# A change to a kernel

A Trainium2 kernel in Tile. Each change is traced through the code before it is run; then its result is given, and at the end why.

## The inputs

From the reference program:

~~~python
D_MODEL = 1024
BATCH = 1
SEQ = 512
DEPTH = 1
CHUNK = 64
D_MLSTM = D_MODEL // 2
D_POOL = D_MODEL - D_MLSTM
N_HEADS = 4
HEAD_DIM = D_MLSTM // N_HEADS
CONV_WIDTH = 4
POOL_WINDOWS = (2, 4, 8, 16)
N_POOL_GROUPS = len(POOL_WINDOWS)
POOL_GROUP_DIM = D_POOL // N_POOL_GROUPS
N_EXPERT_GROUPS = 4
EXPERTS_PER_GROUP = 8
N_EXPERTS = N_EXPERT_GROUPS * EXPERTS_PER_GROUP
TOP_K = 2
D_EXPERT = D_MODEL // 2
MOE_BLOCK = 128
EPS = 1e-6
COL_U = 0
COL_V = COL_U + D_MLSTM
COL_O = COL_V + D_MLSTM
COL_I = COL_O + D_MLSTM
COL_F = COL_I + N_HEADS
COL_P = COL_F + N_HEADS
IN_COLS = COL_P + D_POOL
DEPTH_2 = 2
N_A = DEPTH_2 // 2
N_B = DEPTH_2 - N_A
CHUNK_2 = 128
D_GATE = D_MODEL
N_GROUPS = 8
GROUP_DIM = D_GATE // N_GROUPS
N_HEADS_2 = 8
HEAD_DIM_2 = 64
V_DIM = 2 * HEAD_DIM_2
QK_WIDTH = N_HEADS_2 * 2 * HEAD_DIM_2
V_WIDTH = N_HEADS_2 * V_DIM
Q_BLOCK = 128
D_FF = int(math.ceil(8 * D_MODEL / 3 / 256) * 256)
_drawn_inputs = setup_inputs
def setup_inputs(seed=0):
    out = dict(first_inputs(seed))
    for name, value in second_inputs(seed + 1).items():
        if name != "x":
            out[name + "_2"] = value
    return out
def setup_inputs(seed=0):
    import zlib
    import numpy as np
    out = dict(_drawn_inputs(seed))
    spreads = {}
    factors = {'b_igate': 200.0,
     'b_router_group': 3.08,
     'b_router_expert': 2.745,
     'b_norm_2': 3.422,
     'b_lambda_2': 5.873,
     'b_subln_2': 3.441}
    for name, (base, spread) in spreads.items():
        noise = np.random.default_rng([zlib.crc32(name.encode()), seed]).standard_normal(out[name].shape)
        drawn = base * np.exp(spread * noise) if base else spread * noise
        out[name] = jnp.asarray(drawn.astype(out[name].dtype))
    for name, factor in factors.items():
        out[name] = (out[name] * factor).astype(out[name].dtype)
    return out
~~~

## The kernel

This version passes the check below. Parts that the changes do not touch are left out, as marked.

~~~python
import math
from contextlib import ExitStack
import numpy as np
import concourse.bass as bass
import concourse.bacc as bacc
import concourse.tile as tile
from concourse import mybir
from concourse.bass_utils import run_bass_kernel_spmd
F32 = mybir.dt.float32
F32R = mybir.dt.float32r
I32 = mybir.dt.int32
AF = mybir.ActivationFunctionType
OP = mybir.AluOpType
AX = mybir.AxisListType
S = 512
D = 1024
NT = 4
# ... lines 18 to 57 left out
def _consts():
    p = np.arange(128)
    parts = {
        "ident": np.eye(128),
# ... lines 62 to 96 left out
def layout(a):
# ... lines 98 to 139 left out
    for p in range(4):
        c = slice(p * 256, p * 256 + 256)
# ... lines 142 to 179 left out
class Stream:
    PAIRS = (("w0", "w1"), ("w2", "w3"))
    def __init__(self, K, order):
        self.K, self.order = K, order
        self.loaded = self.split = self.next = self.free = 0
# ... lines 185 to 188 left out
    def fill(self):
# ... lines 190 to 192 left out
        while self.loaded < self.stop:
# ... lines 194 to 198 left out
            t = self.K.sb(f"r{self.rturn}", [128, 2048])
            self.rturn += 1
            self.K.nc.sync.dma_start(t[:, :n], ap)
            self.raw[i] = t
            self.loaded += 1
    def _split(self, i, later=False):
        ap, n, kind, _, gain = self.order[i]
        K = self.K
# ... lines 207 to 209 left out
        hi, lo = K.sb(h, [128, 2048], F32R), K.sb(l, [128, 2048], F32R)
        raw = self.raw.pop(i)
        def piece(c, g):
            if g is None:
                K.act(hi[:, c], raw[:, c])
                K.tt(lo[:, c], raw[:, c], hi[:, c], OP.subtract)
            else:
                K.act(hi[:, c], raw[:, c], AF.Copy, scale=g)
                K.stt(lo[:, c], raw[:, c], g, hi[:, c], OP.mult, OP.subtract)
        if gain is not None:
            m, g = n // len(gain), lambda k: K.col(*gain[k])
# ... lines 221 to 223 left out
        self.rest = [lambda k=k: piece(slice(k * m, k * m + m), g(k)) for k in range(n // m)]
# ... lines 225 to 236 left out
    def get(self, later=False):
# ... lines 238 to 240 left out
        if later:
# ... lines 242 to 244 left out
            self.pair[i] = hi, lo = [self.K.sb(t, [128, 2048], F32R) for t in (h, l)]
            raw = self.raw.pop(i)
            self.K.act(hi[:, :n], raw[:, :n])
            self.rest = [lambda: self.K.tt(lo[:, :n], raw[:, :n], hi[:, :n], OP.subtract), lambda: self.done.add(i)]
            self.split = i + 1
# ... lines 250 to 252 left out
    def run(self, i=-1):
        while self.split < len(self.order):
            j, kind = self.split, self.order[self.split][2]
# ... lines 256 to 258 left out
            self.split += 1
        self.fill()
class Ring:
    PLACES = ("t0", "t1", "r1", "w2", "w3", "r0", "w0", "w1", "r2", "r3", "t2", "t3", ("a8", "a9"), ("a10", "a11"), ("a6", "a7"))
    def __init__(self, K):
        self.K, self.order, self.loaded, self.used, self.at, self.tiles = K, [], 0, 0, {}, {}
# ... lines 265 to 270 left out
    def fill(self, most=1000):
        K = self.K
        while self.loaded < min(most, len(self.order), self.used + len(self.PLACES)):
# ... lines 274 to 276 left out
            if p >= 30:
                src = K.ap["we"][FIRST[p - 30] * 6 + c]
            else:
                if p not in self.at:
                    self.at[p] = K.nc.sync.value_load(K.ordi[0:1, p:p + 1], min_val=0, max_val=6 * (NE - 1))
                src = K.ap["we"][bass.ds(self.at[p] + c, 1)].rearrange("o p c -> (o p) c")
            if isinstance(tags, str):
                t = K.sb(tags, [128, 2048])
                K.nc.sync.dma_start(t, src)
                self.tiles[i] = [t[:, k * 512:(k + 1) * 512] for k in range(4)]
            else:
                self.tiles[i] = []
                for h, tag in enumerate(tags):
                    t = K.sb(tag, [128, 1024])
                    K.nc.sync.dma_start(t, src[:, h * 1024:(h + 1) * 1024])
# ... lines 292 to 298 left out
class Pair:
    def __init__(self, *banks):
        self.banks = banks
    def __getitem__(self, i):
        return self.banks[i[1]][(i[0],) + tuple(i[2:])]
class Kern:
    def __init__(self, ctx, tc, ap, where):
        self.tc, self.nc, self.ap, self.where = tc, tc.nc, ap, where
        self.pool = ctx.enter_context(tc.tile_pool(name="sb", bufs=1))
        self.pp = ctx.enter_context(tc.tile_pool(name="ps", bufs=1, space=bass.MemoryType.PSUM))
        self.dr = ctx.enter_context(tc.tile_pool(name="dr", bufs=1, space=bass.MemoryType.DRAM))
# ... lines 310 to 314 left out
    def sb(self, tag, shape, dtype=F32, bufs=1):
        self.uid += 1
        return self.pool.tile(shape, dtype, name=f"{tag}_{self.uid}", tag=tag, bufs=bufs)
    def ps(self, i):
        return Pair(*[self.bank(2 + 2 * i + k) for k in range(2)])
    def bank(self, i):
        self.uid += 1
        return self.pp.tile([128, 512], F32, name=f"q{i}_{self.uid}", tag=f"q{i}", bufs=1)
    def banks4(self, i=None):
# ... lines 324 to 330 left out
        return [a[:, 0], a[:, 1], self.bank(0), self.bank(1)]
    def mm(self, out, l, r, start, stop):
        self.nc.tensor.matmul(out, lhsT=l, rhs=r, start=start, stop=stop)
    def mm3(self, out, l, r, start, stop):
        (lh, ll), (rh, rl) = l, r
        self.mm(out, lh, rh, start, False)
        self.mm(out, lh, rl, False, False)
        self.mm(out, ll, rh, False, stop)
    def act(self, out, in_, f=AF.Copy, **kw):
        return self.nc.scalar.activation(out, in_, f, **kw)
    def tt(self, out, a, b, op):
        return self.nc.vector.tensor_tensor(out=out, in0=a, in1=b, op=op)
# ... lines 343 to 354 left out
    def slot(self, i, shape, dtype=F32):
        return self.sb(f"a{i}", shape, dtype)
    def bc(self, ap, o, n):
        return bass.AP(tensor=ap.tensor, offset=ap.offset + o, ap=[[0, 128], [1, n]])
    def const(self, name):
        o, n = COFF[name]
        return self.cst[:, o:o + n]
# ... lines 362 to 383 left out
    def bcast_cols(self, out, cols, n):
        for i in range(n):
            self.nc.tensor.transpose(out[:, i * 128:(i + 1) * 128], cols[:, i:i + 1].to_broadcast([128, 128]),
                                     self.const("ident"))
    def stats_add(self, x, dt, tag="sqacc", scale=1.0):
# ... lines 389 to 391 left out
        else:
            t = self.sb("sqt", [128, S], bufs=2)
            self.act(t, x, AF.Square, scale=scale)
            self.tt(self.sq[tag], self.sq[tag], t, OP.add)
    def sums(self, out, tag="sqacc"):
        for t in range(NT):
            self.mm(out[:, t:t + 1], self.sq[tag][:, t * 128:(t + 1) * 128], self.const("ones")[:, :1], True, True)
    def rstd(self, bank, tag="sqacc"):
        self.sums(bank, tag)
        ms = self.sb("ms", [128, NT])
        self.ts(ms, bank[:, :NT], 1.0 / D, EPS, OP.mult, OP.add)
        return self.rsqrt(ms, NT, "rs")
    def rstd_last(self, b1, b2, between=lambda: None):
        for i, (q, b) in enumerate(((0, b1), (DT - 1, b2))):
            for t in range(NT):
                self.mm(b[:, t:t + 1], self.sq[q][:, t * 128:(t + 1) * 128], self.const("ones")[:, :1], True, True)
            if i == 0:
                m1 = self.sb("rf1", [128, NT])
                self.ts(m1, b[:, :NT], 1.0 / D, EPS, OP.mult, OP.add)
        between()
        ms = self.sb("ms", [128, NT])
        self.stt(ms, b2[:, :NT], 1.0 / D, m1, OP.mult, OP.add)
        return self.rsqrt(ms, NT, "rs")
    def square(self, d):
        t = self.sb("sqacc", [128, S]) if d == 0 else self.slot(9 + d % 4, [128, S]) if d % 4 in (1, 2) else self.sb("sqt", [128, S], bufs=2)
        self.act(t, self.xT[:, d], AF.Square)
# ... lines 418 to 422 left out
    def spread(self, bank, y):
        self.bcast_cols(bank, y, NT)
        r = self.sb("rstdB", [128, S])
        self.act(r, bank)
        return r
    def factor(self, f, at=None, rcol=None):
        half = self.half
        at = at or FACTOR_AT
        def steps():
# ... lines 432 to 435 left out
            bank = lambda: self.bank(0) if half == 0 else self.ps(0)[:, 0]
            y = self.rstd(bank())
# ... lines 438 to 441 left out
            f["r"] = self.spread(bank(), y)
        self.bg.append(steps())
    def split(self, hi, lo, x):
        self.act(hi, x)
        self.tt(lo, x, hi, OP.subtract)
# ... lines 447 to 460 left out
    def group(self, specs, acts, banks, weights_stationary=True, start=True, stop=True, done=None, ahead=None):
        for ci, kts in enumerate(specs):
# ... lines 463 to 468 left out
            for u, (i, o) in enumerate(units):
# ... lines 470 to 476 left out
                if weights_stationary:
                    c = slice(i * 512 + o * 128, i * 512 + o * 128 + 128)
                    self.mm3(banks[o], (wh[:, c], wl[:, c]), acts[kt], st, sp)
                else:
                    c, r = slice(o * 128, o * 128 + 128), slice(i * 512, i * 512 + 512)
# ... lines 482 to 485 left out
    def order(self):
        o = []
        def w(name, nraw=4, gain=None):
            k, i = self.where[name]
            o.append((self.ap[k][i], 2048 if k == "w2" else 1024, "split", nraw, gain))
        for j in range(8):
            o.append((self.ap["wa"][j], 932, "split", 2, None))
# ... lines 493 to 531 left out
    def load(self):
        nc, ap = self.nc, self.ap
        c1 = self.sb("E", [1, D], bufs=2)
# ... lines 535 to 541 left out
        self.xT = self.sb("xT", [128, DT, S])
        for q in range(4):
            nc.sync.dma_start(self.xT[:, 2 * q:2 * q + 2].rearrange("p a t -> p (a t)"), ap["x"][:, q * 1024:(q + 1) * 1024])
        self.ws = Stream(self, self.order())
        self.ada_n = [0, 0]
        self.ada_t = [self.sb(f"r{2 + i}", [128, 2, D]) for i in range(2)]
        self.ada_fill(2)
        self.ws.stop = 1
        self.ws.fill()
        self.ada_fill()
        self.ws.stop = self.ws.hold = self.wide
        self.ws.fill()
        self.small = self.sb("small", [128, NSMALL])
        self.gb = self.sb("gb", [4, 2])
        nc.gpsimd.dma_start(self.gb, ap["gb"])
        self.rbias = self.sb("rbias", [128, 36])
        nc.gpsimd.dma_start(self.rbias, self.bc(ap["rows"], 0, 36))
        self.rc = self.sb("rc", [1, 96 + NOVER])
        nc.gpsimd.dma_start(self.rc, ap["rconsts"])
        self.mod = self.sb("mod", [128, 48])
        self.fa = self.sb("fa", [128, 8])
    def ada_buf(self, k):
        return self.ada_t[k % 4 // 2][:, k % 2]
    def ada_fill(self, most=48):
        done, k = self.ada_n
        while k < min(most, 48, done + 4):
            self.nc.sync.dma_start(self.ada_buf(k), self.ap["w_ada"][k])
            k += 1
        self.ada_n[1] = k
    def clear(self):
        self.y2 = self.dr.tile([2 * S, D], F32, name="y2")
        z = self.slot(9, [128, D])
        self.nc.gpsimd.memset(z, 0.0)
        for i in range(8):
            self.nc.gpsimd.dma_start(self.y2[i * 128:(i + 1) * 128], z)
    def load_late(self):
        self.nc.sync.dma_start(self.cst[:, 256:], self.ap["consts"][:, 256:])
        self.nc.sync.dma_start(self.small, self.ap["small"])
    def tmp(self):
        return self.sb("ht", [128, S], bufs=2)
    def mixer(self):
        nc = self.nc
        xT = self.xT
        one = self.slot(0, [1, 128])
        nc.vector.memset(one, 1.0)
        self.crow = self.sb("E", [128, D], bufs=2)
        b = self.ps(0)
        for i in range(2):
            self.mm(b[:, i], one, self.c1[:, i * 512:(i + 1) * 512], True, True)
        for dt in range(DT):
            t = self.sq[dt] = self.slot(4 + dt, [128, S])
            self.act(t, xT[:, dt], AF.Square)
            if dt >= 6:
                i = dt - 6
                self.act(self.crow[:, i * 512:(i + 1) * 512], b[:, i])
            if dt > 1:
                self.tt(self.sq[dt % 2], self.sq[dt % 2], t, OP.add)
        self.sq[DT - 1] = self.sq[1]
        self.tt(self.fa, self.col("final_g", 0, 8), self.col("a_norm_2", 0, 8), OP.mult)
# ... lines 601 to 609 left out
        y = self.rstd_last(self.bank(0), self.bank(1), lambda: self.modulation(self.mod[:, 0:1]))
# ... lines 611 to 620 left out
        rB0 = self.bank(0)
        self.bcast_cols(rB0, y, NT)
        xrt = [self.slot(i, [128, 2, S]) for i in range(4)]
        xr = [xrt[j // 2][:, j % 2] for j in range(DT)]
        self.tt(xr[0], xT[:, 0], rB0, OP.mult)
# ... lines 626 to 628 left out
        for j in range(1, DT):
            if j < 2:
                self.tt(xr[j], xT[:, j], rB, OP.mult)
            else:
                nc.gpsimd.tensor_tensor(out=xr[j], in0=xT[:, j], in1=rB, op=OP.mult)
# ... lines 634 to 636 left out
            kw = dict(scale=A1[:, j:j + 1], bias=self.mod[:, 8 + j:9 + j])
            t = self.tmp()
            self.act(hl[j][0], xr[j], AF.Identity, **kw)
            self.act(t, xr[j], AF.Identity, **kw)
            return t
        t = operand(0)
        self.tt(hl[0][1], t, hl[0][0], OP.subtract)
        acc(1)
        scales(1)
        t = operand(1)
        for j in range(DT):
            wh, wl = w
            if 1 <= j < 6:
                scales(j + 2)
            if j < 7:
                w = self.ws.get()
                self.tt(hl[j + 1][1], t, hl[j + 1][0], OP.subtract)
            if j == 0:
                scales(j + 2)
            if j < 6:
# ... lines 657 to 663 stand in the diff
            xh, xl = hl[j]
            for i in range(3) if j == 0 else (None,):
                for o in (4, 5, 6, 7, 0, 1, 2, 3):
                    c = slice(o * 128, o * 128 + 128) if o < 4 else slice(512, 548) if o == 4 else slice(548 + (o - 5) * 128, 676 + (o - 5) * 128)
                    out = banks[o][:36] if o == 4 else banks[o]
                    if j:
                        self.mm3(out, (wh[:, c], wl[:, c]), hl[j], False, j == 7)
                    else:
                        self.mm(out, (wh, wh, wl)[i][:, c], (xh, xl, xh)[i], i == 0, False)
        gs = self.sb("gs", [36, S])
        self.act(gs, banks[4][:36])
        pr = [self.slot(10 + i, [128, 2, S]) for i in range(2)]
        praw, pw = [pr[0][:, 0], pr[0][:, 1], pr[1][:, 0]], pr[1][:, 1]
        for g in range(3):
            self.act(praw[g], banks[5 + g])
        vtt = [self.slot(4 + i, [128, 2, 2, 257]) for i in range(2)]
        vT = [vtt[t // 2][:, t % 2] for t in range(NT)]
        for t in vtt:
            nc.vector.memset(t[:, :, :, 128:129], 1.0)
        uct = [self.slot(i, [128, 2, S]) for i in range(2)]
        uc = [uct[h // 2][:, h % 2] for h in range(NH)]
        plt = [self.slot(2 + i, [128, 2, S]) for i in range(2)]
# ... lines 686 to 697 left out
        def pool(g, raw):
# ... lines 699 to 710 left out
            P.tensor_tensor(out=out, in0=out, in1=raw, op=OP.subtract)
# ... lines 712 to 718 left out
            taps(1)
            next(g)
            silu(0)
            silu(1)
            tap(2)
            tap(3)
            for _ in g:
                pass
            for _ in range(17):
                yield
            taps(2)
            taps(3)
            silu(2)
            silu(3)
            for g in range(3):
                pool(g, praw[g])
        self.bg.append(side())
        vb = self.banks4(1)
        self.group(self.HALVES, hl, vb, weights_stationary=False)
        for t in range(NT):
            v = vb[t].rearrange("p (a b e) -> p a b e", a=2, b=2)
            for i in range(2):
                self.act(vT[t][:, :, 129 * i:129 * i + 128], v[:, :, i])
        wh, wl = self.ws.get()
        b = self.ps(0)
        for k in range(8):
            c = slice(k * 128, k * 128 + 128)
            self.mm3(b[:, 0], (wh[:, c], wl[:, c]), hl[k], k == 0, k == 7)
        self.act(praw[0], b[:, 0])
        pool(3, praw[0])
        bp = self.sb("bp", [128, 4])
        self.tt(bp, self.col("b_pool", 0, 4), self.col("pool_scale", 0, 4), OP.mult)
        def pool_out(g, b):
            self.mm(b, self.small_w("w_pool", g * 128, 128), pooled[g], True, True)
            self.act(pooled[g], b, AF.Identity, scale=self.col("pool_scale", g), bias=bp[:, g:g + 1])
        qk = []
        def query_key(h, b):
            self.mm(b[:, 0], self.small_w("w_q", h * 128, 128), uc[h], True, True)
            self.mm(b[:, 1], self.small_w("w_k", h * 128, 128), uc[h], True, True)
            t = self.slot(6 + h, [128, 2, S])
            self.act(t[:, 0], b[:, 0], AF.Copy, scale=128.0 ** -0.5)
            self.act(t[:, 1], b[:, 1])
            qk.append((t[:, 0], t[:, 1]))
        pool_out(0, b[:, 1])
        query_key(0, self.ps(2))
        pool_out(1, self.bank(0))
        self.gate_cols()
        query_key(1, self.ps(1))
        pool_out(2, self.bank(0))
# ... lines 768 to 778 left out
        def sigmoid(o):
            if o == 0:
                t = self.slot(10, [128, 2, S])
# ... lines 782 to 786 left out
        def pooled_parts():
            yield
            pool_out(3, self.bank(6))
            for g in range(4):
# ... lines 791 to 795 left out
                self.tt(lo, pooled[g], hi, OP.subtract)
# ... lines 797 to 801 left out
        def residual(bk, g, then=None):
            def done(o):
# ... lines 804 to 806 left out
                self.stt(xT[:, d], bk[o], self.mod[:, 16 + d:17 + d], xT[:, d], OP.mult, OP.add)
# ... lines 808 to 817 left out
        self.h2t = [self.slot(i, [128, 2, S]) for i in range(4)]
        h2 = [self.h2t[dt // 2][:, dt % 2] for dt in range(DT)]
        def logits(dt):
            for i in range(2):
                self.mm(self.lT[64 * i:64 * i + 36], self.small_w("w_r", (dt + i) * 36, 36), h2[dt + i], dt == 0, dt == 6)
        def shift():
            self.lT = self.ps(0)[:, 0]
            sb = self.ps(1)
            for dt in range(DT):
                self.mm(sb[:, 0, :36], self.mod[:, 32 + dt:33 + dt].to_broadcast([128, 128]), self.small_w("w_r", dt * 36, 36), dt == 0, dt == 7)
# ... lines 828 to 845 left out
        def then(d):
# ... lines 847 to 849 left out
            if d < 7:
                self.act(h2[d], xT[:, d], AF.Copy, scale=self.G2[:, d:d + 1])
            next(sq, None)
            if d == 7:
                self.rs = self.rstd_last(self.bank(3), self.bank(4))
                self.act(h2[d], xT[:, d], AF.Copy, scale=self.G2[:, d:d + 1])
# ... lines 856 to 879 left out
        self.stt(t, t, 1.0, self.crow, OP.mult, OP.mult, accum_out=out)
# ... lines 881 to 900 left out
    def gate_rows(self, gs):
        nc = self.nc
        self.rows_t = self.sb("E", [128, 2, S], bufs=2)
        fg, a = self.rows_t[:4, 0], self.rows_t[:4, 1]
        b, c = self.sb("W", [4, S], bufs=2), self.sb("W", [4, S], bufs=2)
# ... lines 906 to 915 left out
        self.stt(a, b, -1.0, a, OP.add, OP.subtract)
# ... lines 917 to 919 left out
        self.tt(c, c, a, OP.subtract)
        self.stt(fg, fg, 0.0, c, OP.min, OP.subtract)
        nc.vector.tensor_tensor_scan(a, fg, ig, 0.0, OP.add, OP.max)
        nc.vector.memset(c, 0.0)
        for t in range(NT):
            s = slice(t * 128, t * 128 + 128)
            nc.vector.tensor_tensor_scan(b[:, s], fg[:, s], c[:, s], 0.0, OP.add, OP.add)
        self.tt(ig, ig, b, OP.subtract)
        self.bm, self.gm, self.gi = fg, a, ig
        self.tt(fg, b, a, OP.subtract)
        self.td = self.sb("totd", [4, NH, NT])
        self.tt(self.td, self.const("ident")[:4, :4].unsqueeze(2).to_broadcast([4, NH, NT]),
                b[:, 127::128].unsqueeze(1).to_broadcast([4, NH, NT]), OP.mult)
    def gate_cols(self):
        nc = self.nc
        tr = self.bank(1)
        for t in range(NT):
            s = slice(t * 128, t * 128 + 128)
            nc.tensor.transpose(tr[:, 4 * t:4 * t + 4], self.gi[:, s], self.const("ident")[:4, :4])
            nc.tensor.transpose(tr[:, 16 + 4 * t:20 + 4 * t], self.gm[:, s], self.const("ident")[:4, :4])
        self.mm(tr[:, 32:48], self.const("ones")[:4, :], self.td.rearrange("p h c -> p (h c)"), True, True)
# ... lines 941 to 950 left out
    def mlstm(self, qk, vT, uc, so, yl):
        nc = self.nc
        num, bms = [None] * NH, [None] * NH
        Pa, Pb = self.slot(11, [128, 2, S]), self.sb("gs", [128, 256])
# ... lines 955 to 964 left out
        def row(h):
            while any(e[0] // 4 <= h - 2 and e[2] < 3 for e in live) or (b := take(0, 1)) is None:
                yield
            t = self.bank(b)
            self.mm(t, self.const("ident")[:4, h:h + 1].to_broadcast([4, 128]), self.bm, True, True)
            yield
            r = self.sb("sqt", [128, S], bufs=2)
# ... lines 972 to 974 left out
        def unit(h, t, b):
            n, c = (t + 1) * 128, slice(t * 128, t * 128 + 128)
            sp, bm = self.bank(b), bms[h]
            for j in range(t + 1):
                r = slice(j * 128, j * 128 + 128)
                self.mm(sp[:, r], qk[h][1][:, r], qk[h][0][:, c], True, True)
            W = self.sb("W", [128, S], bufs=2)
            self.stt(W[:, c], bm[:, c], self.colx[:, t, t, h:h + 1], self.const("mneg"), OP.add, OP.add)
            yield
            for j in range(t):
                self.act(W[:, j * 128:j * 128 + 128], bm[:, c], AF.Exp, bias=self.colx[:, j, t, h:h + 1])
            self.act(W[:, c], W[:, c], AF.Exp)
            yield
            self.tt(P[t][:, :n], sp[:, :n], W[:, :n], OP.mult)
# ... lines 989 to 993 left out
            pv = self.bank(b)
            for j in range(t + 1):
                self.mm(pv[:, :129], P[t][:, j * 128:(j + 1) * 128], vT[j][:, a, 128 * i:128 * i + 129], j == 0, j == t)
            yield
            if t == 0:
                num[h] = self.slot(5 + h, [128, NT, 128]) if h else self.rows_t[:, 1].rearrange("p (t e) -> p t e", t=NT)
# ... lines 1000 to 1005 left out
        def scales(h0):
            s = slice(h0, h0 + 2)
# ... lines 1008 to 1020 left out
        def output(h):
# ... lines 1022 to 1032 left out
            b = self.bank(i)
            for t in range(NT):
                nc.tensor.transpose(b[:, t * 128:(t + 1) * 128], num[h][:, t], self.const("ident"))
# ... lines 1036 to 1043 left out
            self.tt(lo, t1, hi, OP.subtract)
# ... lines 1045 to 1086 left out
    def route(self):
# ... lines 1088 to 1094 left out
        lb = self.bank(1)
        for t in range(NT):
            self.mm(lb[:, t * 36:t * 36 + 36], lT[:, t * 128:(t + 1) * 128], self.const("halves")[:100], True, True)
        self.h2d = self.dr.tile([S, D], F32, name="h2d")
        for t in range(NT):
            bk = self.ps((1, 2, 0)[t % 3])
            for dt in range(DT):
                nc.tensor.transpose(bk[:, dt // 4, (dt % 4) * 128:(dt % 4) * 128 + 128], h2[dt][:, t * 128:(t + 1) * 128],
                                    self.const("ident"))
            ht = self.slot(4 + t, [128, D])
            for i in range(2):
                self.act(ht[:, i * 512:(i + 1) * 512], bk[:, i], AF.Copy, scale=rs[:, t:t + 1])
            nc.sync.dma_start(self.h2d[t * 128:(t + 1) * 128], ht)
        self.xg = [self.slot(i, [128, D]) for i in range(2)]
# ... lines 1109 to 1139 left out
        for t in range(NT):
            self.mm(cb[:32, 0, 0:32], self.const("ones")[:, :32], Af[:, 2, t], t == 0, t == NT - 1)
        for t in range(NT):
            self.mm(cb[:32, 0, 32:33], Af[:, 2, t], self.const("ones")[:, :1], t == 0, t == NT - 1)
        rk = self.bank(0)
        self.mm(rk[:, :128], self.const("lower"), Af[:, 2].rearrange("p t e -> p (t e)"), True, False)
        for u in range(3):
            self.mm(rk[:, u * 32 + 32:128], self.const("ones"), Af[:, 2, u].unsqueeze(1).to_broadcast([128, 3 - u, 32]), False, u == 2)
# ... lines 1148 to 1152 left out
        self.ts(more[:, :32], self.const("ident")[:32, :32], place[:, 0:1], None, OP.mult)
        pb = cb[:, 1]
        self.mm(pb[:, 0:32], self.const("ones")[:32, :], more[:, :32], True, True)
        self.ts(more[:, 32:], self.const("places")[:32], place[:, 0:1], None, OP.is_equal)
        self.mm(cb[0:1, 0, 64:96], self.const("at6")[:32], more[:, 32:], True, True)
# ... lines 1158 to 1179 left out
        pay = self.sb("W", [128, 8, 2, NU], F32R, bufs=2)
        tab = self.bank(1)
        def onehots(blk):
# ... lines 1183 to 1186 left out
            oh = self.sb("E", [128, 8, 128], F32R, bufs=2)
# ... lines 1188 to 1191 left out
        def table(oh, out, v):
            for i in range(8):
                self.mm(out, oh[:, i], v(i // NT, i % NT), i == 0, i == 7)
# ... lines 1195 to 1200 left out
        self.tok = self.sb("tok", [128, NU])
# ... lines 1202 to 1204 left out
        def later():
            eg = self.sb("eg", [128, NT, 4])
            self.tt(eg, L[:, :, 0:4], gm.unsqueeze(2).to_broadcast([128, NT, 4]), OP.subtract)
# ... lines 1208 to 1211 left out
            self.tt(d, m2, m1, OP.subtract)
# ... lines 1213 to 1223 left out
            self.ts(self.tok, tab[:, 224:224 + NU], 1024.0, None, OP.add)
# ... lines 1225 to 1233 left out
            taken = self.sb("W", [128, 96], bufs=2)
            self.ts(taken, tab[:, 32:128], 0.0, None, OP.is_lt)
            yield
            self.mm(tab[0:1, 128:224], self.const("ones")[:, 0:1], taken, True, True)
            yield
            self.gidxo, self.sidxo = (self.sb(n, [128, 96], I32) for n in ("gidxo", "sidxo"))
            z = self.sb("W", [128, 96], bufs=2)
# ... lines 1241 to 1244 left out
            fp = self.sb("W", [1, 3, 96], bufs=2)
# ... lines 1246 to 1255 left out
            for i in range(2):
                lst = self.sb("E", [1, m, 96], bufs=2)
# ... lines 1258 to 1275 left out
    def scatter(self, y, idx):
        self.nc.gpsimd.indirect_dma_start(out=self.y2[:, :], out_offset=bass.IndirectOffsetOnAxis(ap=idx, axis=0),
# ... lines 1278 to 1282 left out
    def gated(self, yo, b, g):
        for i in range(2):
            self.stt(yo[:, i * 512:(i + 1) * 512], b[:, i], g, self.gf[i], OP.mult, OP.mult)
    def experts(self):
# ... lines 1287 to 1293 left out
        self.gf = [self.sb("sqt", [128, S], bufs=2) for _ in range(2)]
# ... lines 1295 to 1297 left out
        def parts(n):
            u = UNITS[n]
            return [slice(128 * i // len(u), 128 * (i + 1) // len(u)) for i in range(len(u))]
        def x_t(n):
            b = self.ps(1)
            x = self.xg[n % 2]
            for k in range(8):
                nc.tensor.transpose(b[:, k // 4, (k % 4) * 128:(k % 4) * 128 + 128], x[:, k * 128:(k + 1) * 128], self.const("ident"))
            t = XT[n] = self.slot(2, [128, D])
            self.turned(t, b)
        def products(n, out, lhs, first, last):
            c = parts(n)
            ts = self.ring.get(len(c))
            for i in range(4):
                for t, p in zip(ts, c):
                    self.mm(out[p], lhs[:, i * 128 + p.start:i * 128 + p.stop], t[i], first and i == 0, last and i == 3)
# ... lines 1314 to 1317 left out
        def act_t(n):
            b = self.bank(0)
            a = ACT[n]
            for k in range(4):
                nc.tensor.transpose(b[:, k * 128:k * 128 + 128], a[:, k * 128:(k + 1) * 128], self.const("ident"))
            t = ACT[n] = self.sb("gs", [128, 512])
            self.act(t, b)
        def down(n, between=None):
            t = ACT.pop(n)
            b = self.ps(2)
            yo = self.slot((5, 3)[n % 2], [128, D])
            i = UCOL[UNITS[n][0]]
            for g in range(2):
                products(n, b[:, g], t, True, True)
                self.tt(yo[:, g * 512:(g + 1) * 512], b[:, g], self.gf[g], OP.mult)
                if g == 0 and between:
                    between()
            if n < NU - 1:
                self.scatter(yo, self.sidx[:, i:i + 1])
            return yo
        def gate(n, banks):
            sg = self.slot(4, [128, 2, 512])
# ... lines 1340 to 1344 left out
        late = self.route_later()
        next(late)
        for n in range(NU - 1):
            banks = self.ps(0)
            gu(n, 0, banks)
            if n == 0:
                next(late)
            elif n > 1:
                act_t(n - 1)
            if n + 2 < NU:
                self.gather(n + 2)
            gu(n, 1, banks)
            if n > 1:
                next(late, None)
            gate(n, banks)
            x_t(n + 1)
            if n == 0:
                act_t(0)
                down(0)
            elif n > 1:
                down(n - 1)
        n = NU - 1
        act_t(n - 1)
        down(n - 1)
        self.overflow()
        i = UCOL[UNITS[n][0]]
        self.hot = self.sb("W", [128, S], bufs=2)
        self.onehot(self.hot, self.tok[:, i:i + 1])
        banks = self.ps(0)
        gu(n, 0, banks)
        gu(n, 1, banks)
        gate(n, banks)
        self.ya = [[self.slot((8, 9, 10, 11, 6, 7, 0, 1)[2 * t + k], [128, D]) for k in range(2)] for t in range(NT)]
        for t in range(NT):
            if t % 2 == 0:
                self.ws.stop = self.wide + 1 + t // 2
                self.ws.fill()
            for k in range(2):
                nc.sync.dma_start(self.ya[t][k], self.y2[k * S + t * 128:k * S + (t + 1) * 128])
        act_t(n)
        def split():
            self.ws.hold = len(self.ws.order)
            self.ws.run()
        self.yo = down(n, split)
    def onehot(self, out, tok):
        for t in range(NT):
            self.ts(out[:, t * 128:(t + 1) * 128], self.const("slots"), tok, -128.0 * t, OP.subtract, OP.is_equal)
    def overflow(self):
        nc, tc = self.nc, self.tc
        _, (n,) = nc.values_load_multi_w_load_instructions(self.over[0:1, 0:1], min_val=0, max_val=NOVER)
        with tc.For_i(0, n, 1) as i:
            pr = self.sb("opr", [1, 2], I32)
            nc.vector.tensor_copy(pr[:, 0:1], self.over[0:1, bass.ds(i + 1, 1)])
            nc.vector.tensor_copy(pr[:, 1:2], self.over[0:1, bass.ds(i + 1 + NOVER, 1)])
            p = nc.vector.value_load(pr[0:1, 0:1], min_val=0, max_val=95)
            e = nc.sync.value_load(pr[0:1, 1:2], min_val=0, max_val=NE - 1)
            gi = self.sb("ogi", [128, 1], I32)
            nc.vector.tensor_copy(gi, self.gidxo[:, bass.ds(p, 1)])
            tok = self.sb("otok", [128, 1])
            nc.vector.tensor_copy(tok, gi)
            ga = self.sb("oga", [128, 1])
            nc.vector.tensor_copy(ga, self.gates[:, bass.ds(p + NU, 1)])
            x = self.slot(10, [128, D])
            nc.vector.memset(x, 0.0)
            nc.gpsimd.indirect_dma_start(out=x, out_offset=None, in_=self.h2d[:, :],
                                         in_offset=bass.IndirectOffsetOnAxis(ap=gi[:, 0:1], axis=0),
                                         bounds_check=S - 1, oob_is_err=False)
            b = self.ps(1)
            for k in range(8):
                nc.tensor.transpose(b[:, k // 4, (k % 4) * 128:(k % 4) * 128 + 128], x[:, k * 128:(k + 1) * 128], self.const("ident"))
            xt = self.slot(11, [128, D])
            self.turned(xt, b)
            def weights(c):
                src = self.ap["we"][bass.ds(e * 6 + c, 1)].rearrange("o p c -> (o p) c")
                ks = []
                for h in range(2):
                    w = self.slot((0, 1, 8, 9)[2 * (c % 2) + h], [128, 1024])
# ... lines 1422 to 1425 left out
            for c in range(4):
                w = weights(c)
                for k in range(4):
                    kk = 4 * (c // 2) + k
                    self.mm(gub[:, c % 2], xt[:, kk * 128:kk * 128 + 128], w[k], kk == 0, kk == 7)
            sg = self.slot(6, [128, 2, 512])
            self.act(sg[:, 0], gub[:, 0], AF.Silu)
            self.tt(sg[:, 1], sg[:, 0], gub[:, 1], OP.mult)
            b = self.bank(0)
            for k in range(4):
                nc.tensor.transpose(b[:, k * 128:k * 128 + 128], sg[:, 1, k * 128:(k + 1) * 128], self.const("ident"))
            at = self.slot(7, [128, 512])
            self.act(at, b)
            yb = self.ps(2)
            for g in range(2):
                w = weights(4 + g)
                for k in range(4):
                    self.mm(yb[:, g], at[:, k * 128:k * 128 + 128], w[k], k == 0, k == 3)
            yo, hot = self.slot(10, [128, D]), self.slot(11, [128, S])
            self.gated(yo, yb, ga)
            self.onehot(hot, tok)
            for d in range(DT):
                b = self.bank(4 + d % 2)
                self.mm(b, yo[:, d * 128:(d + 1) * 128], hot, True, True)
                self.tt(self.xT[:, d], b, self.xT[:, d], OP.add)
    def combine(self):
        nc = self.nc
        ya = self.ya
        self.ws.stop = len(self.ws.order)
        ht = [self.sb(f"t{i}", [128, 2, 2, S], F32R) for i in range(4)]
        hl = [(ht[d // 2][:, d % 2, 0], ht[d // 2][:, d % 2, 1]) for d in range(DT)]
        def tile(t):
            c = slice(t * 128, (t + 1) * 128)
            b = Pair(*[self.bank(i) for i in ((0, 1), (6, 7))[t % 2]])
            xs = [self.xT[:, 4 * a:4 * a + 4, c] for a in range(2)]
            for a in range(2):
                y, y2 = (ya[t][k][:, a * 512:a * 512 + 512] for k in range(2))
                self.tt(y, y, y2, OP.add)
            for a in range(2):
                for i in range(4):
                    k = slice(a * 512 + i * 128, a * 512 + i * 128 + 128)
                    self.mm(b[:, a, i * 128:i * 128 + 128], ya[t][0][:, k], self.const("ident"), True, False)
                    self.mm(b[:, a, i * 128:i * 128 + 128], self.yo[:, k], self.hot[:, c], False, True)
                self.tt(xs[a], b[:, a].rearrange("p (b t) -> p b t", b=4), xs[a], OP.add)
            for i in range(4):
                self.act(ht[i][:, :, 0, c], xs[i // 2][:, 2 * (i % 2):2 * (i % 2) + 2])
            for i in range(4):
                self.tt(ht[i][:, :, 1, c], xs[i // 2][:, 2 * (i % 2):2 * (i % 2) + 2], ht[i][:, :, 0, c], OP.subtract)
        return hl, tile
    HALVES = ([0, 1, 2, 3], [4, 5, 6, 7])
    def gmlp(self, hl, tile):
        nc = self.nc
        self.ws.lazy = True
        xT = self.xT
        wsp, bsp = self.slot(8, [128, 8, 128]), self.slot(9, [128, D])
        nc.gpsimd.dma_start(wsp.rearrange("p g t -> p (g t)"), self.ap["wsp"])
        nc.gpsimd.dma_start(bsp, self.bc(self.ap["rows"], 36, D))
        rcol = self.sb("rcol", [128, NT])
        f = {}
        def factors():
            for _ in range(21):
                yield
                if self.late:
                    self.late.pop(0)()
            b = self.ps(2)
            r1 = self.sb("rf1", [128, NT])
            nc.vector.tensor_copy(r1, self.rstd(b[:, 0]))
            self.sums(b[:, 1], "gs")
            ms = self.sb("ms", [128, NT])
            self.stt(ms, b[:, 1, :NT], 1.0 / D, r1, OP.mult, OP.mult)
            self.tt(ms, ms, r1, OP.mult)
# ... lines 1497 to 1500 left out
        def ahead(t):
# ... lines 1502 to 1505 left out
            if t == NT - 2:
                for dt in range(DT):
                    self.late.append(lambda d=dt: self.stats_add(xT[:, d], d))
                    self.late.append(lambda d=dt: self.stats_add(xT[:, d], d, "gs", scale=self.col("final_g", d)))
                self.bg.append(factors())
        def residual():
            for dt in range(DT):
                yield
                yield
                self.stt(xT[:, dt], xT[:, dt], self.col("final_g", dt), f["r1B"], OP.mult, OP.mult)
        v = [self.slot(t, [128, D]) for t in range(NT)]
# ... lines 1517 to 1533 left out
        for t in range(NT):
            self.ts(v[t], v[t], mv[:, t, 0:1], y[:, t:t + 1], OP.subtract, OP.mult)
        zt = [self.slot(4 + i, [128, 2, S]) for i in range(4)]
        z = [zt[d // 2][:, d % 2] for d in range(DT)]
        zl = [None] * 8
        def gates(o, bk, g):
            while "rB" not in f:
                yield
            t = self.tmp() if o < 2 else self.sb("W", [128, S], bufs=2)
# ... lines 1543 to 1549 left out
            a = self.slot((8, 9, 10, 11, 0, 1, 2, 3)[4 * g + o], [128, 2, S], F32R)
# ... lines 1551 to 1554 left out
            self.tt(lo, t, hi, OP.subtract)
        def spreads():
# ... lines 1557 to 1561 left out
            f["r1B"] = self.sb("sqt", [128, S], bufs=2)
# ... lines 1563 to 1566 left out
            for g in range(8):
                b = self.bank(g % 2)
                for t in range(NT):
                    self.mm(b[:, t * 128:(t + 1) * 128], v[t][:, g * 128:(g + 1) * 128], wsp[:, g], True, True)
# ... lines 1571 to 1585 left out
    def residual_stage(self, specs, acts, gain=None, last=True, plain=False):
        hl = self.tpairs() if gain is not None or plain else None
        for g in range(2):
            bk = self.banks4()
            def done(o, bk=bk, g=g):
                d = 4 * g + o
                x = self.xT[:, d]
# ... lines 1593 to 1602 left out
                if plain:
                    self.tt(lo, x, hi, OP.subtract)
                else:
                    self.stt(lo, x, gain(d), hi, OP.mult, OP.subtract)
            self.group(specs, acts, bk, done=done)
            if last and hl is not None:
                for d in range(4 * g, 4 * g + 4):
                    self.late.append(lambda d=d: self.stats_add(self.xT[:, d], d))
# ... lines 1611 to 1613 left out
    def ffn(self, l, hl, gain=None, plain=False):
# ... lines 1615 to 1617 left out
        for s, n in enumerate(FSL):
            aa = [self.slot(j, [128, 2, S], F32R) for j in range(n)]
            al = [(a[:, 0], a[:, 1]) for a in aa]
            for q in range(n // 2):
                bk, T = self.banks4(), {}
                def done(o, bk=bk, T=T, q=q):
                    while "r" not in f:
                        yield
                    t = self.tmp() if o < 2 else self.sb("W", [128, S], bufs=2)
# ... lines 1627 to 1637 left out
                    self.tt(lo, g, hi, OP.subtract)
# ... lines 1639 to 1644 left out
    def attention(self, hl):
# ... lines 1646 to 1652 left out
        kt = [self.slot(i, [128, 2, S]) for i in range(4)]
        qt = [self.slot(4 + i, [128, 2, S]) for i in range(4)]
        kT = [kt[h // 2][:, h % 2] for h in range(8)]
        qT = [qt[h // 2][:, h % 2] for h in range(8)]
        v = [self.slot(8 + t, [128, D]) for t in range(NT)]
# ... lines 1658 to 1662 left out
        def lambdas():
# ... lines 1664 to 1670 left out
            self.tt(l1, ls[:, 1:2], ls[:, 0:1], OP.subtract)
# ... lines 1672 to 1675 left out
        for j, (n, p) in enumerate(self.QKV):
            bk = self.banks4(0 if j else None)
            if n == "qk":
# ... lines 1679 to 1688 left out
                if p == 0:
                    self.drain()
                    b = self.bank(1)
                    self.mm(b[:, 0:1], self.const("ones")[0:1, :], l1, True, True)
# ... lines 1693 to 1699 left out
            for u, (k, t) in enumerate([(k, t) for k in range(4) for t in range(NT)] + [(k, t) for t in range(NT) for k in range(4, 8)]):
                if u % 2:
                    self.ws.tick()
                c, r = slice(t * 128, t * 128 + 128), slice(k * 256, k * 256 + 256)
# ... lines 1704 to 1712 left out
        for g in range(2):
            bk = self.banks4(0)
            def done(o, bk=bk, g=g):
                x = self.xT[:, 4 * g + o]
# ... lines 1717 to 1721 left out
    def heads(self, qT, kT, v, nlam, sg, ol):
# ... lines 1723 to 1726 left out
        Ea, Eb, Ec = self.sb("E", [128, 2, S], bufs=2), self.sb("E", [128, 2 * S], bufs=2), self.sb("gs", [128, 2, 256])
# ... lines 1728 to 1730 left out
        def softmax(k):
# ... lines 1732 to 1734 left out
            for i in range(2):
                r = slice(64 * i, 64 * i + 64)
                self.mm(sp[:, i, :n], qT[h][r, t * 128:(t + 1) * 128], kT[h][r, :n], True, True)
# ... lines 1738 to 1753 left out
            tp = self.bank(0)
            for j in range(t + 1):
                nc.tensor.transpose(tp[:, j * 128:(j + 1) * 128], E[t][:, 0, j * 128:(j + 1) * 128], self.const("ident"))
# ... lines 1757 to 1761 left out
        def norm(h, y):
            b = self.bank(1)
# ... lines 1764 to 1766 left out
            a = self.slot(h // 2 + 4 * (h % 2), [128, 2, S], F32R)
            ol[h] = (a[:, 0], a[:, 1])
            self.split(*ol[h], t)
        def tail(h):
# ... lines 1771 to 1773 left out
            av = self.bank(1)
            for j in range(NT):
                self.mm(av[:, j * 128:], v[j][:, h * 128:(h + 1) * 128], aTb[h % 2][:, j, j * 128:], j == 0, j == NT - 1)
# ... lines 1777 to 1779 left out
            sq = self.sb("sqt", [128, S], bufs=2)
# ... lines 1781 to 1784 left out
            b = self.bank(1)
            for j in range(NT):
                self.mm(b[:, j:j + 1], sq[:, j * 128:(j + 1) * 128], self.const("ones")[:, :1], True, True)
# ... lines 1788 to 1799 left out
        while k < 32 or live or tails:
# ... lines 1801 to 1811 left out
            if k < 32 and clock >= started + ATT_PACE and k // 4 < self.ready[0] and (k == 0 or at[k - 1] >= 2) and (k < 4 or at[k - 4] >= 7):
                if k % 4 == 0:
                    Lh[k // 4] = self.sb("W", [128, S], bufs=2)
# ... lines 1815 to 1821 left out
            if tails:
                try:
                    next(tails[0])
                except StopIteration:
                    tails.pop(0)
            clock += 1
            yield
    def finish(self):
        nc = self.nc
        self.drain()
        y = self.rstd_last(*[self.bank(i) for i in ((1, 0) if self.half else (2, 3))])
        rB = self.bank(1 if self.half else 2)
        self.bcast_cols(rB, y, NT)
        for dt in range(DT):
            o = self.slot(dt, [128, S])
            self.stt(o, self.xT[:, dt], self.col("final_norm_2", dt), rB, OP.mult, OP.mult)
            (nc.sync if dt % 2 else nc.scalar).dma_start(self.ap["out"][dt], o)
def build(nc, ap, where):
    with tile.TileContext(nc) as tc, ExitStack() as ctx:
        K = Kern(ctx, tc, ap, where)
        K.load()
        K.mixer()
        K.route()
        K.experts()
        hl = K.gmlp(*K.combine())
        hl = K.ffn(0, hl, plain=True)
        hl = K.attention(hl)
        K.ffn(1, hl)
        K.finish()
def program(arrs, where):
    nc = bacc.Bacc("TRN2", target_bir_lowering=False, num_devices=1)
    ap = {}
    for n, v in arrs.items():
        ap[n] = nc.dram_tensor(f"in_{n}", v.shape, mybir.dt.from_np(v.dtype), kind="ExternalInput").ap()
    ap["out"] = nc.dram_tensor("out_0_dram", (DT, 128, S), F32, kind="ExternalOutput").ap()
    build(nc, ap, where)
    return nc
def kernel(**inputs):
    arrs, where = layout({k: np.asarray(v) for k, v in inputs.items()})
    nc = program(arrs, where)
    r = run_bass_kernel_spmd(nc, [{f"in_{n}": v for n, v in arrs.items()}], core_ids=[0])
    out = r.results[0]["out_0_dram"]
    return np.ascontiguousarray(out.reshape(D, S).T).reshape(1, S, D)
~~~

## The check

Each version is built for the chip and then run in the instruction-level simulator with its race detector on. The run must end, and the outputs must be finite and agree with the reference within bounds. A version can fail by a data race, a semaphore race, a deadlock, NaN or inf, wrong values, a read of memory that it has not written, or a refusal by the build. The simulator fills memory that was never written with NaN and refuses most reads of bytes that still belong to an earlier tile. Tile gives a tile its slot at its first write; tiles of one tag take their slots in the order in which the code first writes them, while other ready work may be reordered; a deadlock over slots is found when the kernel is built.

## Change 1, to the kernel above

~~~diff
--- before.py
+++ after.py
@@ -657,7 +657,7 @@
                 t = operand(j + 2)
             if j == 3:
                 self.load_late()
-                self.clear()
+                self.y2 = self.dr.tile([2 * S, D], F32, name="y2")
             if j == 7:
                 self.ws.ahead = 1
                 self.ws.run()
~~~

### Trace

1. The diff has one hunk, in the `j == 3` branch of the mixer's operand loop. `self.clear()` is replaced by the bare `self.y2 = self.dr.tile([2 * S, D], F32, name="y2")`. This drops the slot-9 tile `z` [128, 1024] (tag `a9`), one GpSimd memset, and eight `nc.gpsimd.dma_start` writes of `z` into the rows of `y2`. The DRAM tile keeps its name, shape [1024, 1024] and dtype. No PSUM bank is touched.

2. Does every later user still find the name? `scatter` writes through `out=self.y2[:, :]`, and `experts` reads `self.y2[k * S + t * 128:k * S + (t + 1) * 128]`. `self.y2` is still assigned at `j == 3`, before `route` and `experts`, so the handle exists. The shape is unchanged and there is nothing here for the build to refuse.

3. Does the `a9` tag suffer from losing `z`? Before it, `self.slot(4 + dt, ...)` at dt = 5 takes `a9` for a square. Among the later users shown are the ring's `("a8", "a9")`, `weights(c)` in the overflow loop and `self.slot((8, 9, ...))` for `ya`. Each of them makes its own tile and writes it. None reads `z`, and removing one holder from a one-slot tag only shortens the chain. No deadlock follows from it.

4. Do waits go with the removed block? Tile draws them from accesses. The eight clears wrote `y2` and the scatters then followed them. Without the clears the first writer of `y2` is the scatter for n = 0, issued in `down(0)`. The `ya` loads on sync read `y2` after the scatters were recorded on the same tile, so they still depend on them. No unordered pair of accesses appears. The GpSimd neighbours, the x-times-rB products for j >= 2, use other slots.

5. Which rows of `y2` are written now? The clear wrote i = 0 (rows 0 to 127), i = 3 (384 to 511) and i = 7 (896 to 1023), so all 1024. Now only the scatters write. They sit under `if n < NU - 1:` in `down(n)`. n = 0 scatters, a middle n scatters, and the last n = NU - 1 returns `yo` without a scatter.

6. Where do the last unit's results go? `self.onehot(self.hot, self.tok[:, i:i + 1])` builds a selection, and `combine` multiplies `self.yo[:, k]` by `self.hot[:, c]`. They therefore reach xT through TensorE and never pass through `y2`. The overflow loop likewise ends in `self.tt(self.xT[:, d], b, self.xT[:, d], OP.add)`, with no write to `y2`. The (token, choice) pairs assigned to the last unit or to overflow thus have `y2` rows that no instruction writes.

7. Could those rows be skipped on the read side? In the read loop, t = 0 with k = 0 reads rows 0 to 127 and with k = 1 rows 512 to 639; t = 2 reads 256 to 383 and 768 to 895; t = 3 reads 384 to 511 and 896 to 1023. Together the reads cover all 1024 rows, with no mask. With S = 512 and TOP_K = 2 there are 1024 pairs, one row each, so full coverage would need every pair in units 0 to NU - 2.

8. Might the scatters cover every row after all? The index construction and the end of `scatter` are left out. What is printed is that the last unit gets a real product and a one-hot add. If its pairs also had finite rows in `y2`, `combine` would count them twice, so in the passing code those rows held the clear's zeros. Only an empty last unit and no overflow would avoid the gap. `UNITS` and the drawn routing are not shown, but 1024 pairs spread over 32 experts make that unlikely.

9. What follows from one unwritten row? The loaded `ya[t][k]` row holds the fill, NaN. `self.tt(y, y, y2, OP.add)` makes that token's partition NaN. The matmul against `ident` contracts over partitions, so NaN times 0 contaminates all 128 columns of the block, not only that token. `self.tt(xs[a], b[:, a]..., xs[a], OP.add)` puts it in xT, then `gmlp`, `ffn` and attention carry it to `out`. No min, max or select in `combine` removes it.

10. Weighing: name, slot and ordering questions close. The missing zeros stand as the fault on every schedule. Its origin is a read of DRAM never written. The tile as a whole does have a writer, the scatter, and the DMA merely copies the fill, so the visible failure should be NaN at the `combine` add and onwards. A report as an unwritten read is the second possibility; a pass needs an empty last unit.

Verdict before the run: it produces NaN or inf (chance of passing: 4 in 100).

### Result

The version produced NaN or inf.

~~~text
NonfiniteError: y2_352 has 1024 nan elements, 0.78125%
~~~

## Why change 1 failed

Another version passed the same check. Against the failing version (the hunks that bear on the fault; 3 others are left out):

~~~diff
--- before.py
+++ after.py
@@ -570,10 +570,8 @@
         self.ada_n[1] = k
     def clear(self):
         self.y2 = self.dr.tile([2 * S, D], F32, name="y2")
-        z = self.slot(9, [128, D])
-        self.nc.gpsimd.memset(z, 0.0)
         for i in range(8):
-            self.nc.gpsimd.dma_start(self.y2[i * 128:(i + 1) * 128], z)
+            self.nc.scalar.dma_start(self.y2[i * 128:(i + 1) * 128], self.zero)
     def load_late(self):
         self.nc.sync.dma_start(self.cst[:, 256:], self.ap["consts"][:, 256:])
         self.nc.sync.dma_start(self.small, self.ap["small"])
@@ -657,7 +655,8 @@
                 t = operand(j + 2)
             if j == 3:
                 self.load_late()
-                self.y2 = self.dr.tile([2 * S, D], F32, name="y2")
+                self.zero = self.slot(9, [128, D])
+                nc.gpsimd.memset(self.zero, 0.0)
             if j == 7:
                 self.ws.ahead = 1
                 self.ws.run()
@@ -739,6 +738,7 @@
             v = vb[t].rearrange("p (a b e) -> p a b e", a=2, b=2)
             for i in range(2):
                 self.act(vT[t][:, :, 129 * i:129 * i + 128], v[:, :, i])
+        self.clear()
         wh, wl = self.ws.get()
         b = self.ps(0)
         for k in range(8):
~~~

The message counts 1024 NaN elements as 0.78125%, so the checked access has 131072 elements, or 128 × 1024. That is the shape of one load `nc.sync.dma_start(self.ya[t][k], self.y2[...])`, and 1024 elements fit one whole row of it. Which `t` and `k` it was is not printed.

The change left `self.y2 = self.dr.tile([2 * S, D], F32, name="y2")` without the eight clearing DMAs. The only writers left are the scatters, guarded by `if n < NU - 1:`. The last unit returns `yo`, which `combine` adds through `self.hot`, and the overflow loop adds straight into `self.xT`. Pairs handled there likely own the unwritten row; the index code is left out. The loads read all 1024 rows without a mask, so that row gives the simulator's NaN fill.

The repair fills `self.zero` with a memset and restores eight writes in `clear`, called in the mixer before any scatter. They cover rows 0 to 1023, so this cures the fault: the missing rows are true zeros in the sum.

The rule about NaN fill comes from the check's description, and the need for zeros from `self.tt(y, y, y2, OP.add)`. A chip (not run) would add whatever that DRAM held, so its result would be wrong too unless those bytes happened to be zero; the DRAM need not hold NaN there.

The trace in hindsight. The forecast was right. Steps 5 to 7 decided it: scatters leave out the last unit while the loads cover all 1024 rows. Step 10 is false in "the visible failure should be NaN at the `combine` add and onwards": the message names `y2_352`, the DRAM tile, with 131072 elements checked, so the report came at the load of `y2`. The spread in step 9 through the add and the matmul was thus never reached in this run. The row, slot and loop numbers of the other steps recount correctly. Step 8 rested on left-out index lines and on a likelihood about the routing; the result settles that at least one row stayed unwritten, though not whether the last unit or the overflow owned it.

To carry over. When a change removes the clearing of a buffer that is filled by scatter and then read whole, check that the scatters reach every row read, looking for units whose results take another path.
